# A change to a kernel

A Trainium2 kernel in raw Bass. Each change is traced through the code before it is run; then its result is given, and at the end why.

## The inputs

From the reference program:

~~~python
D_MODEL = 1024
BATCH = 1
SEQ = 256
DEPTH = 2
DEC_BATCH = 8
DEC_SEQ = 8
PAST_LEN = 2048
PAGE_SIZE = 128
N_META = 16
MIX_WIDTH = D_MODEL
POOL_WIDTH = MIX_WIDTH // 2
CONV_WIDTH = MIX_WIDTH - POOL_WIDTH
POOL_WINDOWS = (2, 4, 8, 16)
N_POOL_GROUPS = len(POOL_WINDOWS)
POOL_GROUP = POOL_WIDTH // N_POOL_GROUPS
POOL_BUF = max(POOL_WINDOWS) - 1
CONV_KERNEL = 31
CONV_BUF = CONV_KERNEL - 1
IN_COLS = POOL_WIDTH + 2 * CONV_WIDTH
D_FF = ((8 * D_MODEL // 3 + 255) // 256) * 256
N_EXPERTS = 8
TOP_K = 2
EXPERT_FF = 7 * D_MODEL // 2
N_DENSE = (DEPTH + 1) // 2
N_MOE = DEPTH // 2
RMS_EPS = 1e-6
LN_EPS = 1e-5
kernel_name = 'hybrid_pool_conformer_conv_decoder_step'
_drawn_inputs = setup_inputs
def setup_inputs(seed: int = 0) -> dict:
    key = jax.random.key(seed)
    ks = jax.random.split(key, 24)
    f32 = jnp.float32
    def nrm(k, shape, scale):
        return jax.random.normal(k, shape, f32) * scale
    return {
        'x_prompt': nrm(ks[0], (BATCH, SEQ, D_MODEL), 1.0),
        'x_sample': nrm(ks[1], (DEC_BATCH, DEC_SEQ, D_MODEL), 1.0),
        'state_pool': nrm(ks[2], (DEPTH, DEC_BATCH, POOL_BUF, POOL_WIDTH), 1.0),
        'state_conv': nrm(ks[3], (DEPTH, DEC_BATCH, CONV_BUF, CONV_WIDTH), 0.5),
        'meta_tokens': nrm(ks[4], (N_META, D_MODEL), 1.0),
        'norm1_g': 1.0 + nrm(ks[5], (DEPTH, D_MODEL), 0.02),
        'w_in': nrm(ks[6], (DEPTH, D_MODEL, IN_COLS), D_MODEL ** -0.5),
        'pool_w': nrm(ks[7], (DEPTH, N_POOL_GROUPS, POOL_GROUP, POOL_GROUP), POOL_GROUP ** -0.5),
        'pool_scale': 1.0 + nrm(ks[8], (DEPTH, POOL_WIDTH), 0.02),
        'conv_dw_w': nrm(ks[9], (DEPTH, CONV_KERNEL, CONV_WIDTH), CONV_KERNEL ** -0.5),
        'conv_dw_b': nrm(ks[10], (DEPTH, CONV_WIDTH), 0.02),
        'conv_ln_g': 1.0 + nrm(ks[11], (DEPTH, CONV_WIDTH), 0.02),
        'conv_ln_b': nrm(ks[12], (DEPTH, CONV_WIDTH), 0.02),
        'conv_pw_w': nrm(ks[13], (DEPTH, CONV_WIDTH, CONV_WIDTH), CONV_WIDTH ** -0.5),
        'w_out': nrm(ks[14], (DEPTH, MIX_WIDTH, D_MODEL), MIX_WIDTH ** -0.5),
        'norm2_g': 1.0 + nrm(ks[15], (DEPTH, D_MODEL), 0.02),
        'ffn_w_gate': nrm(ks[16], (N_DENSE, D_MODEL, D_FF), D_MODEL ** -0.5),
        'ffn_w_up': nrm(ks[17], (N_DENSE, D_MODEL, D_FF), D_MODEL ** -0.5),
        'ffn_w_down': nrm(ks[18], (N_DENSE, D_FF, D_MODEL), D_FF ** -0.5),
        'router_w': nrm(ks[19], (N_MOE, D_MODEL, N_EXPERTS), D_MODEL ** -0.5),
        'moe_w_gate': nrm(ks[20], (N_MOE, N_EXPERTS, D_MODEL, EXPERT_FF), D_MODEL ** -0.5),
        'moe_w_up': nrm(ks[21], (N_MOE, N_EXPERTS, D_MODEL, EXPERT_FF), D_MODEL ** -0.5),
        'moe_w_down': nrm(ks[22], (N_MOE, N_EXPERTS, EXPERT_FF, D_MODEL), EXPERT_FF ** -0.5),
        'final_norm_g': 1.0 + nrm(ks[23], (D_MODEL,), 0.02),
    }
def setup_inputs(seed=0):
    import zlib
    import numpy as np
    out = dict(_drawn_inputs(seed))
    spreads = {}
    factors = {}
    for name, (base, spread) in spreads.items():
        noise = np.random.default_rng([zlib.crc32(name.encode()), seed]).standard_normal(out[name].shape)
        drawn = base * np.exp(spread * noise) if base else spread * noise
        out[name] = jnp.asarray(drawn.astype(out[name].dtype))
    for name, factor in factors.items():
        out[name] = (out[name] * factor).astype(out[name].dtype)
    return out
~~~

## The kernel

This version passes the check below. Parts that the changes do not touch are left out, as marked.

~~~python
from contextlib import ExitStack
import concourse.bass as bass
from concourse import mybir
F32 = mybir.dt.float32
F32R = mybir.dt.float32r
I32 = mybir.dt.int32
U32 = mybir.dt.uint32
ALU = mybir.AluOpType
ACT = mybir.ActivationFunctionType
AX_X = mybir.AxisListType.X
ds = bass.ds
P = 128
MM_BANKS = 6
RAW = 6
SPLIT = 3
SLOT = 2048
RSQRT_SEED = float(0x5F3759DF)
def hybrid_trunk(nc, x_prompt, x_sample, state_pool, state_conv, meta_tokens, norm1_g, w_in, pool_w,
                 pool_scale, conv_dw_w, conv_dw_b, conv_ln_g, conv_ln_b, conv_pw_w, w_out, norm2_g,
                 ffn_w_gate, ffn_w_up, ffn_w_down, router_w, moe_w_gate, moe_w_up, moe_w_down,
                 final_norm_g, y_prompt, y_sample, pool_p, conv_p, pool_s, conv_s):
    D = x_prompt.shape[2]
    SEQ, META = x_prompt.shape[1], meta_tokens.shape[0]
    DB, DS = x_sample.shape[0], x_sample.shape[1]
    L = w_in.shape[0]
    PW = state_pool.shape[3]
    CW = state_conv.shape[3]
    PB, CB = state_pool.shape[2], state_conv.shape[2]
    TAPS = conv_dw_w.shape[1]
    FF = ffn_w_gate.shape[2]
    NE = router_w.shape[2]
    EF = moe_w_gate.shape[3]
    KD = D // P
    TP = META + SEQ
    T = TP + DB * DS
    TT = T // 3
    KC = CW // P
    NG = PW // P
    NFT = FF // P
    WINDOWS = [2 << g for g in range(NG)]
    assert (L, KD, KC, NG, T % 3) == (2, 8, 4, 4, 0) and TT <= P
    PSEG, CSEG = PB + TP, CB + TP
    PS1, CS1 = PB + DS, CB + DS
    PEXT, CEXT = PSEG + DB * PS1, CSEG + DB * CS1
    HB = DB // 2
    WIN_ORDER = [2, 4, 3, 5, 0, 1]
    PE_TILES, DVE_TILE = (0, 2, 3), 1
    Y_ORDER = (1, 0, 2, 3)
    DIAG_TAPS = SLOT // P
    PE_TAPS = (TAPS, TAPS, TAPS - 6)
    DIAG_PARTS = [[(0, DIAG_TAPS), (DIAG_TAPS, n)] for n in PE_TAPS]
    N_DIAG = 2 * len(PE_TILES)
    S_DIAG, S_POOL_W, S_PW, S_OUT = 6, 6 + N_DIAG, 8 + N_DIAG, [(9 if i else 7) + N_DIAG + max(i - 1, 0) for i in range(4)]
    MIX_SLOTS = 12 + N_DIAG
    DOWN_PARTS = [[6, 6, 5, 5], [6, 6, 5, 5], [8, 8, 6], [8, 8, 6]]
    FFN_BASE = MIX_SLOTS
    N_GU = 2 * (FF // 256)
    DOWN_BASE = FFN_BASE + N_GU
    MIX_BASE = [0, DOWN_BASE + sum(len(x) for x in DOWN_PARTS)]
    MOE_BASE = MIX_BASE[1] + MIX_SLOTS
    NJ = EF // 512
    ES = 6 * NJ
    assert ES % RAW == 0
    NSEL = NE + 6
    def gate_slot(j):
        return 0 if j == 0 else 6 * j - 2
    def up_slot(j):
        return gate_slot(j) + 2
    def down_slot(j):
        return 6 * j + 8 if j < NJ - 1 else 6 * j + 4
    HALF_DONE = (5, KD - 1)
    GROUP = {}
    def plan(*names):
        for name in names:
            GROUP[name] = len(GROUP)
# ... lines 76 to 90 left out
    N_GROUPS = len(GROUP)
    with ExitStack() as ctx:
        def sem(name):
            return ctx.enter_context(nc.semaphore(name))
        def sb(name, shape, dt=F32, at=ctx):
            return at.enter_context(nc.sbuf_tensor(name, shape, dt))
# ... lines 97 to 102 left out
        before = sb("before", [P, P])
# ... lines 104 to 111 left out
        NG1, NG2, PSC, DWB, LNG, LNB = (0, KD), (16, KD), (32, NG), (40, KC), (48, KC), (56, KC)
        def col(l, which, k):
            c = which[0] + l * which[1] + k
            return params[:, c:c + 1]
        def tap(l, c, j):
            at = 64 + (l * KC + c) * TAPS + j
            return params[:, at:at + 1]
# ... lines 119 to 128 left out
        m_hi = sb("m_hi", [P, KD, T], F32R, mixer)
        m_lo = sb("m_lo", [P, KD, T], F32R, mixer)
# ... lines 131 to 179 left out
        POS = sb("POS", [TT, 3, NSEL], F32, moe)
        GT = sb("GT", [TT, 3, NSEL], F32, moe)
# ... lines 182 to 192 left out
        ps = ctx.enter_context(nc.psum_tensor("ps", [P, 8, 512], F32))
        SUM_BANK, TOKEN_SUMS = ps[:, 6, 0:T], ps[0:TT, 7, 0:3]
        G_, U_, T_, X0, X1, X2 = (ps[:, i, :] for i in (0, 1, 2, 5, 6, 7))
        D_ = ps[:, 3:5, :]
        landed = [sem(f"landed{i}") for i in range(RAW)]
        hi_done, lo_done, w_used = sem("hi_done"), sem("lo_done"), sem("w_used")
        mm_done, evac = sem("mm_done"), sem("evac")
# ... lines 200 to 206 left out
        m_hi_done = sem("m_hi_done")
        e_hi_done, e_lo_done, y_ready = sem("e_hi_done"), sem("e_lo_done"), sem("y_ready")
# ... lines 209 to 214 left out
        rw_landed, conv_step = sem("rw_landed"), sem("conv_step")
# ... lines 216 to 231 left out
        def h_group(i, k):
            return GROUP[[("x", k), ("wout", 0, k), ("down", k)][i]] + 1
        def token_pieces():
            out = []
            for name, start, n in (("meta", 0, META), ("prompt", META, SEQ), ("sample", TP, DB * DS)):
                at = start
                while at < start + n:
                    m = min(start + n, (at // TT + 1) * TT) - at
                    out.append((at // TT, at % TT, m, name, at - start))
                    at += m
            return out
        PIECES = token_pieces()
        SRC = {"meta": meta_tokens, "prompt": x_prompt[0], "sample": x_sample.rearrange("a b d -> (a b) d")}
        DST = {"prompt": y_prompt[0], "sample": y_sample.rearrange("a b d -> (a b) d")}
        def samples(ap):
            return ap.rearrange("p (b t) -> p b t", b=DB)
        def state_dsts(l):
            return [(pool_s[l].rearrange("b r d -> (b r) d"), DB * PB),
                    (conv_s[l, 0:HB].rearrange("b r d -> (b r) d"), DB * PB),
                    (conv_s[l, HB:DB].rearrange("b r d -> (b r) d"), DB * PB),
                    (pool_p[l, 0], PB), (conv_p[l, 0], CB)]
        SUMS = {name: i for i, name in enumerate(
            [("norm", 0), ("spread norm", 0), ("mean", 0), ("var", 0), ("spread var", 0), ("norm", 1),
             ("norm", 2), ("spread norm", 2), ("mean", 1), ("var", 1), ("spread var", 1)])}
        def raw_slot(i):
            return raw[:, i % RAW, :]
        def blk(w, k0, nk, c0, nc_):
            return w[k0 * P:(k0 + nk) * P, c0:c0 + nc_].rearrange("(k p) n -> p k n", p=P), nk, nc_
# ... lines 260 to 278 left out
        SLOTS = dense_slots()
        assert len(SLOTS) == MOE_BASE
        def slot_size(n):
            return SLOTS[n][1] * SLOTS[n][2]
        def is_diag(n):
            return n < MOE_BASE and isinstance(SLOTS[n][0], tuple)
        def loads(n):
            return 16 * sum(not is_diag(m) for m in range(n % RAW, n + 1, RAW))
        DIAG = {MIX_BASE[l] + S_DIAG + k: (l, k) for l in range(L) for k in range(N_DIAG)}
# ... lines 288 to 313 left out
        DENSE_USED, W_BASE = dense_used()
        PASS_USED = [None] * ES
# ... lines 316 to 319 left out
        W_PASS = PASS_USED.count(None)
        N_W = 0
# ... lines 322 to 325 left out
        def wait_used_dense(eng, n):
            s, v = DENSE_USED[n]
            eng.wait_ge(s, v)
        def wait_used_pass(eng, p, i):
            s, per, v = PASS_USED[i % ES]
            if i < 0:
                v -= per
            eng.wait_ge(s, p * per + v)
        def parts(n, size=SLOT):
            return raw[:, n % RAW, 0:size], w_hi[:, n % SPLIT, 0:size], w_lo[:, n % SPLIT, 0:size]
# ... lines 336 to 354 left out
        def split_lo_dense(dve, n):
            r, hi, lo = parts(n, slot_size(n))
            if is_diag(n):
                dve.wait_ge(lo_done, n)
                dve.sem_inc(lo_done, 1)
                return
            dve.wait_ge(hi_done, n + 1)
            nc.vector.tensor_tensor(lo, r, hi.bitcast(F32), ALU.subtract).then_inc(lo_done, 1)
        def split_hi_pass(act, p, i):
            n = MOE_BASE + i
            r, hi, _ = parts(n)
            act.wait_ge(landed[n % RAW], p * (16 * ES // RAW) + loads(n))
            wait_used_pass(act, p, i - SPLIT)
            nc.scalar.activation(hi, r, ACT.Copy).then_inc(hi_done, 1)
        def split_lo_pass(dve, p, i):
            r, hi, lo = parts(MOE_BASE + i)
            dve.wait_ge(hi_done, p * ES + (MOE_BASE + i + 1))
            nc.vector.tensor_tensor(lo, r, hi.bitcast(F32), ALU.subtract).then_inc(lo_done, 1)
        block = ctx.enter_context(nc.Block())
        @block.sync
        def _(sp):
            def reuse(n):
                sp.wait_ge(lo_done, n - RAW + 1)
# ... lines 378 to 425 left out
            def link(ins):
                step[0] += 1
                ins.then_inc(pool_step, 1)
                pool.wait_ge(pool_step, step[0])
# ... lines 430 to 443 left out
            def squares(i):
                if i:
                    pool.wait_ge(sums_done, SUMS[("norm", i - 1)] + 1)
                for k in range(KD):
                    pool.wait_ge(evac, h_group(i, k))
                    if k == 0:
                        link(nc.gpsimd.tensor_tensor(sqs, h[:, 0, :], h[:, 0, :], ALU.mult))
                        continue
                    link(nc.gpsimd.tensor_tensor(sq, h[:, k, :], h[:, k, :], ALU.mult))
                    link(nc.gpsimd.tensor_tensor(sqs, sqs, sq, ALU.add))
                pool.sem_inc(sq_ready, 1)
            def diagonals(l, k):
                n = MIX_BASE[l] + S_DIAG + k
                (_, _, c, a), taps, _ = SLOTS[n]
                if k == 0:
                    pool.wait_ge(tap_hi_done, 1)
                wait_used_dense(pool, n - SPLIT)
                at = (l * KC + c) * TAPS + a
                nc.gpsimd.tensor_tensor(
                    w_hi[:, n % SPLIT, 0:taps * P].rearrange("p (k n) -> p k n", k=taps),
                    ident[:].unsqueeze(1).broadcast_to([P, taps, P]),
                    tap_hi[:, at:at + taps].bitcast(F32).unsqueeze(2).broadcast_to([P, taps, P]), ALU.mult
                ).then_inc(diag_hi_done, 1)
# ... lines 467 to 526 left out
            def fold(x, out):
                n = 2 * NE
                while n > 2:
                    n //= 2
                    link(nc.gpsimd.tensor_tensor(x[:, :, 0:n], x[:, :, 0:n], x[:, :, n:2 * n], ALU.add))
                link(nc.gpsimd.tensor_tensor(out, x[:, :, 0], x[:, :, 1], ALU.add))
# ... lines 533 to 563 left out
        def splitter(eng, split):
            at = [0]
            def to(n):
                while at[0] <= min(n, MOE_BASE - 1):
                    split(eng, at[0])
                    at[0] += 1
            return to, at
        FU = FF // 256
        LOOPS = FU // 3
        GU0 = GROUP[("gu", 0, 0)]
        def gu_bank(uu, x):
            return ps[:, (GU0 + 4 * uu + x) % MM_BANKS, 0:T]
        def split_hi_gu(act, i, s):
            r, hi, _ = parts(FFN_BASE + s)
            act.wait_ge(landed[(FFN_BASE + s) % RAW], i * 16 + loads(FFN_BASE + s))
            act.wait_ge(mm_done, i * 12 + (GU0 + 2 * (s - SPLIT + 1)))
            nc.scalar.activation(hi, r, ACT.Copy).then_inc(hi_done, 1)
        def split_lo_gu(dve, i, s):
            r, hi, lo = parts(FFN_BASE + s)
            dve.wait_ge(hi_done, i * 6 + (FFN_BASE + s + 1))
            nc.vector.tensor_tensor(lo, r, hi.bitcast(F32), ALU.subtract).then_inc(lo_done, 1)
        @block.scalar
        def _(act):
            split_to, split_at = splitter(act, split_hi_dense)
            step = [0]
            for (at, n), w in ((NG1, norm1_g), (NG2, norm2_g), (PSC, pool_scale), (DWB, conv_dw_b),
                               (LNG, conv_ln_g), (LNB, conv_ln_b)):
                act.dma_start(par_rows[at:at + L * n, :], w.rearrange("l (k p) -> (l k) p", p=P)
# ... lines 592 to 594 left out
            def x_hi_parts(i, l, which, ks=range(KD)):
                for k in ks:
                    if k == 0:
                        act.wait_ge(evac, max(h_group(i, 0), GROUP[("params",)] + 1))
                    act.wait_ge(evac, h_group(i, k))
                    nc.scalar.activation(x_hi[:, k, :], h[:, k, :], ACT.Copy, scale=col(l, which, k)
                                         ).then_inc(x_hi_done, 1)
            def mixer_layer(l):
                b = MIX_BASE[l]
                if l == 0:
                    x_hi_parts(0, 0, NG1)
                split_to(b + 2)
                for half in (0, 1):
                    split_to(b + 3 + 2 * half)
                    for i in (0, 1):
                        c = 2 * half + i
# ... lines 611 to 613 left out
                    act.wait_ge(ext_zero, l + 1)
                    for q, c in enumerate(PE_TILES):
                        if c // 2 == half:
                            act.wait_ge(v_done, 8 * l + 2 * c + 1)
# ... lines 618 to 621 left out
                for g in range(NG):
                    split_to(b + S_DIAG + N_DIAG - NG + min(g + 1, NG - 1))
                    if g == 0:
                        act.wait_ge(mm_done, GROUP[("win", l, 2 * WIN_ORDER[-1] + 1)] + 1)
                    if g == NG - 1:
                        split_to(b + S_POOL_W)
                    act.wait_ge(pooled, NG * l + g + 1)
                    nc.scalar.activation(x_hi[:, 4 + g, :], y_pool[:, g, :], ACT.Copy).then_inc(pooled_hi, 1)
                split_to(b + S_OUT[0])
                for c in range(KC):
                    act.wait_ge(ln_centred, KC * l + c + 1)
                    nc.scalar.activation(z[:, c, :], y[:, c, :], ACT.Square).then_inc(ln_sq, 1)
                for g in range(NG):
                    act.wait_ge(mm_done, GROUP[("pool", l, g)] + 1)
                    nc.scalar.activation(m_hi[:, g, :], ps[:, GROUP[("pool", l, g)] % MM_BANKS, 0:T], ACT.Copy,
                                         scale=col(l, PSC, g)).then_inc(m_hi_done, 1)
                split_to(b + S_PW + 1)
                for c in range(KC):
                    act.wait_ge(ln_scaled, KC * l + c + 1)
                    step[0] += 1
                    nc.scalar.activation(z[:, c, :], y[:, c, :], ACT.Silu, scale=col(l, LNG, c), bias=col(l, LNB, c)
                                         ).then_inc(act_step, 1)
                    act.wait_ge(act_step, step[0])
                    nc.scalar.activation(x_hi[:, c, :], z[:, c, :], ACT.Copy).then_inc(ln_act, 1)
                for m in range(KC):
                    act.wait_ge(mm_done, GROUP[("pw", l, m)] + 1)
                    nc.scalar.activation(m_hi[:, NG + m, :], ps[:, GROUP[("pw", l, m)] % MM_BANKS, 0:T], ACT.Copy
                                         ).then_inc(m_hi_done, 1)
                for s in range(4):
                    split_to(b + S_PW + 2 + s)
                    if l == 0:
                        x_hi_parts(1, 0, NG2, (2 * s, 2 * s + 1))
            split_to(0)
            mixer_layer(0)
            def gate_up(i, uu, split):
                u = i * 3 + uu
                split(2 * uu + 2)
                for x in (0, 1):
                    act.wait_ge(gate_scaled, u * 2 + (x + 1))
                    nc.scalar.activation(gs[:, x, :], gs[:, x, :], ACT.Silu).then_inc(silu_done, 1)
                split(2 * uu + 3)
                for x in (0, 1):
                    act.wait_ge(f_ready, u * 2 + (x + 1))
                    nc.scalar.activation(f_hi[:, ds(u * 2 + x, 1), :], us[:, x:x + 1, :], ACT.Copy
                                         ).then_inc(f_hi_done, 1)
# ... lines 667 to 670 left out
            for uu in range(FU - 3 * LOOPS):
                gate_up(LOOPS, uu, lambda s: split_to(FFN_BASE + 6 * LOOPS + s))
            n = DOWN_BASE
            for c, ks in enumerate(DOWN_PARTS):
                for _ in ks:
                    split_to(n + 2)
                    n += 1
                x_hi_parts(2, 1, NG1, (2 * c, 2 * c + 1))
            mixer_layer(1)
            def token_squares(tiles, ready, done):
                for t, i in tiles:
                    ready(t, i)
                    cols = slice(512 * i, 512 * (i + 1))
                    nc.scalar.activation(hn[:, t, cols], yt[:, t, cols], ACT.Square, accum_out=nt[0:TT, t, 2 + i:3 + i]
                                         ).then_inc(done, 1)
# ... lines 686 to 693 left out
            def gathered_hi(p):
                act.wait_ge(gather_done, p * 2 + 2)
                for i, x in enumerate((X0, X1)):
                    nc.scalar.activation(xg_hi[:, 4 * i:4 * i + 4, :], x.rearrange("p (k s) -> p k s", k=4), ACT.Copy
                                         ).then_inc(xg_hi_done, 1)
            def out_hi(p):
                act.wait_ge(d_done, p + 1)
                act.wait_ge(selt_read, p * 2 + 2)
                act.wait_ge(comb_read, p * 6 + 1)
                for i in (0, 1):
                    nc.scalar.activation(o_hi[:, 512 * i:512 * (i + 1)], D_[:, i, :], ACT.Copy, scale=slot_gate[:, 0:1]
                                         ).then_inc(o_hi_done, 1)
# ... lines 706 to 739 left out
        def _(dve):
            split_to, split_at = splitter(dve, split_lo_dense)
            step = [0]
            def link(ins):
                step[0] += 1
                ins.then_inc(dve_step, 1)
                dve.wait_ge(dve_step, step[0])
            def bank(name):
                return ps[:, GROUP[name] % MM_BANKS, :]
            def made(name):
                dve.wait_ge(mm_done, GROUP[name] + 1)
            def rsqrt(a, yy, tt):
                link(nc.vector.tensor_scalar(yy.bitcast(I32), a.bitcast(I32), 1, None, ALU.logical_shift_right))
                link(nc.vector.tensor_scalar(yy.bitcast(I32), yy.bitcast(I32), -1.0, RSQRT_SEED, ALU.mult, ALU.add))
                for _ in range(3):
                    link(nc.vector.tensor_tensor(tt, yy, yy, ALU.mult))
                    link(nc.vector.scalar_tensor_tensor(tt, tt, -0.5, a, ALU.mult, ALU.mult))
                    link(nc.vector.scalar_tensor_tensor(yy, tt, 1.5, yy, ALU.add, ALU.mult))
            def rstd_from_sum(name, n, eps):
                dve.wait_ge(sums_done, SUMS[name] + 1)
                link(nc.vector.tensor_scalar(nrm_a, SUM_BANK, 1.0 / n, eps, ALU.mult, ALU.add))
                dve.sem_inc(sums_read, 1)
                rsqrt(nrm_a, rstd[:], nrm_t)
            def rstd_by_token(name, n, eps):
                dve.wait_ge(sums_done, SUMS[name] + 1)
                link(nc.vector.tensor_scalar(nt[0:TT, :, 0], TOKEN_SUMS, 1.0 / n, eps, ALU.mult, ALU.add))
                dve.sem_inc(sums_read, 1)
                rsqrt(nt[0:TT, :, 0], nt[0:TT, :, 1], nt[0:TT, :, 2])
                nc.vector.tensor_tensor(spread_in.rearrange("p (t n) -> p t n", t=3),
                                        ident[0:TT, 0:TT].unsqueeze(1).broadcast_to([TT, 3, TT]),
                                        nt[0:TT, :, 1:2].broadcast_to([TT, 3, TT]), ALU.mult
                                        ).then_inc(factors_done, 1)
            def x_lo_parts(i, l, which, ks=range(KD)):
                for k in ks:
                    dve.wait_ge(x_hi_done, KD * i + k + 1)
                    nc.vector.scalar_tensor_tensor(x_lo[:, k, :], h[:, k, :], col(l, which, k),
                                                   x_hi[:, k, :].bitcast(F32), ALU.mult, ALU.subtract
                                                   ).then_inc(x_lo_done, 1)
            for k in range(KD):
                made(("x", k))
                nc.vector.tensor_copy(h[:, k, :], bank(("x", k))[:, 0:T]).then_inc(evac, 1)
            split_to(0)
            made(("params",))
            n_par = 64 + L * KC * TAPS
            nc.vector.tensor_copy(params[:], bank(("params",))[:, 0:n_par]).then_inc(evac, 1)
            dve.wait_ge(evac, GROUP[("params",)] + 1)
            def mixer_layer(l):
                b = MIX_BASE[l]
                def conv(chains, taps):
                    for j in taps:
                        for c, pr in chains:
                            if pr:
                                src, dst = conv_ext[:, c, j:j + TP], y[:, c, 0:TP]
                            else:
                                src = samples(conv_ext[:, c, CSEG:CEXT])[:, :, j:j + DS]
                                dst = samples(y[:, c, TP:T])
                            if j == (PE_TAPS[-1] if pr and c == PE_TILES[-1] else 0):
                                ins = nc.vector.tensor_scalar(dst, src, tap(l, c, j), col(l, DWB, c), ALU.mult, ALU.add)
                            else:
                                dve.wait_ge(conv_step, conv_n[0] - len(chains) + 1)
                                ins = nc.vector.scalar_tensor_tensor(dst, src, tap(l, c, j), dst, ALU.mult, ALU.add)
                            ins.then_inc(conv_step, 1)
                            conv_n[0] += 1
                OWN = [(DVE_TILE, True), (DVE_TILE, False), (PE_TILES[0], False)]
                OTHERS = [(PE_TILES[1], False), (PE_TILES[2], False)]
                if l == 0:
                    x_lo_parts(0, 0, NG1)
                split_to(b + 1)
                if l == 0:
                    dve.wait_ge(rw_landed, 16)
                    for k in range(KD):
                        nc.vector.tensor_scalar(rwg[:, k, :], rw[:, k, :], col(1, NG2, k), None, ALU.mult).then_inc(rwg_done, 1)
                split_to(b + 2)
                rstd_by_token(("norm", 2 * l), D, 1e-6)
                split_to(b + 3)
                dve.wait_ge(sums_done, SUMS[("spread norm", 2 * l)] + 1)
                link(nc.vector.tensor_copy(rstd[:], SUM_BANK))
                dve.sem_inc(sums_read, 1)
                for half in (0, 1):
                    s0 = 2 * half
                    split_to(b + s0 + 2)
                    if half:
                        conv(OWN, range(0, 4))
                    for i in (0, 1):
                        g = ("win", l, 2 * WIN_ORDER[s0] + i)
                        made(g)
                        nc.vector.scalar_tensor_tensor(z[:, i, :], bank(g)[:, 0:T], 0.5, rstd[:], ALU.mult, ALU.mult
                                                       ).then_inc(evac, 1)
                    split_to(b + s0 + 3)
                    if half:
                        conv(OWN, range(4, 8))
                    for i in (0, 1):
                        g = ("win", l, 2 * WIN_ORDER[s0 + 1] + i)
                        made(g)
                        link(nc.vector.tensor_tensor(z[:, 2 + i, :], bank(g)[:, 0:T], rstd[:], ALU.mult))
                        dve.sem_inc(z_scaled, 1)
                        dve.sem_inc(evac, 1)
                    if half == 0:
                        made(("past_pool", l))
                        nc.vector.tensor_copy(
                            pool_ext[:, :, PSEG:PEXT].rearrange("p g (b t) -> p g b t", b=DB)[:, :, :, 0:PB],
                            bank(("past_pool", l))[:, 0:NG * DB * PB].rearrange("p (g b t) -> p g b t", g=NG, b=DB)
                        ).then_inc(evac, 1)
                        for i in (0, 1):
                            made(("past_conv", l, i))
                            nc.vector.tensor_copy(
                                conv_ext[:, 2 * i:2 * i + 2, CSEG:CEXT].rearrange("p g (b t) -> p g b t", b=DB)[:, :, :, 0:CB],
                                bank(("past_conv", l, i))[:, 0:2 * DB * CB].rearrange("p (g b t) -> p g b t", g=2, b=DB)
                            ).then_inc(evac, 1)
                        dve.wait_ge(ext_zero, l + 1)
                    for i in (0, 1):
                        c = 2 * half + i
                        dve.wait_ge(tanh_done, KC * l + c + 1)
                        nc.vector.scalar_tensor_tensor(conv_ext[:, c, CB:CSEG], z[:, 2 + i, 0:TP], 1.0, z[:, i, 0:TP],
                                                       ALU.add, ALU.mult).then_inc(v_done, 1)
                        nc.vector.scalar_tensor_tensor(samples(conv_ext[:, c, CSEG:CEXT])[:, :, CB:CS1],
                                                       samples(z[:, 2 + i, TP:T]), 1.0, samples(z[:, i, TP:T]),
                                                       ALU.add, ALU.mult).then_inc(v_done, 1)
                    dve.wait_ge(v_done, 8 * l + 4 * (half + 1))
                    dve.wait_ge(evac, GROUP[("past_conv", l, 1)] + 1)
                    for q, c in enumerate(PE_TILES):
                        if c // 2 == half:
                            dve.wait_ge(e_hi_done, len(PE_TILES) * l + q + 1)
                            nc.vector.tensor_tensor(e_lo[:, q, :], conv_ext[:, c, 0:CSEG], e_hi[:, q, :].bitcast(F32),
                                                    ALU.subtract).then_inc(e_lo_done, 1)
                def pool_in(s):
                    for i in (0, 1):
                        g = 2 * WIN_ORDER[s] + i
                        made(("win", l, g))
                        link(nc.vector.tensor_tensor(pool_ext[:, g, PB:PSEG], bank(("win", l, g))[:, 0:TP],
                                                     rstd[:, 0:TP], ALU.mult))
                        nc.vector.tensor_tensor(samples(pool_ext[:, g, PSEG:PEXT])[:, :, PB:PS1],
                                                samples(bank(("win", l, g))[:, TP:T]), samples(rstd[:, TP:T]),
                                                ALU.mult).then_inc(evac, 1)
                def conv_from_pe(c):
                    made(("conv", l, c))
                    if c == PE_TILES[-1]:
                        link(nc.vector.tensor_tensor(y[:, c, 0:TP], bank(("conv", l, c))[:, 0:TP], y[:, c, 0:TP], ALU.add))
                    else:
                        link(nc.vector.tensor_scalar(y[:, c, 0:TP], bank(("conv", l, c))[:, 0:TP], col(l, DWB, c), None,
                                                     ALU.add))
                    dve.sem_inc(evac, 1)
                    dve.sem_inc(y_ready, 1)
                if l == 0:
                    dve.wait_ge(tap_hi_done, 1)
                    nc.vector.tensor_tensor(tap_lo[:], params[:, 64:], tap_hi[:].bitcast(F32), ALU.subtract
                                            ).then_inc(tap_lo_done, 1)
                for p in (4, 5):
                    split_to(b + p + 2)
                    conv(OWN, range(4 * p - 8, 4 * p - 4))
                    pool_in(p)
                conv(OWN, range(16, TAPS))
                dve.wait_ge(conv_step, conv_n[0])
                dve.sem_inc(y_ready, 1)
                split_to(b + S_POOL_W - 1)
                conv_from_pe(PE_TILES[0])
                conv(OTHERS, range(PE_TAPS[-1]))
                dve.wait_ge(conv_step, conv_n[0])
                conv(OTHERS + [(PE_TILES[-1], True)], range(PE_TAPS[-1], TAPS))
                dve.wait_ge(conv_step, conv_n[0])
                conv_from_pe(PE_TILES[1])
                def pooled_low(g):
                    dve.wait_ge(pooled_hi, NG * l + g + 1)
                    nc.vector.tensor_tensor(x_lo[:, 4 + g, :], y_pool[:, g, :], x_hi[:, 4 + g, :].bitcast(F32),
                                            ALU.subtract).then_inc(pooled_lo, 1)
                for g in range(NG - 1):
                    pooled_low(g)
                conv_from_pe(PE_TILES[2])
                split_to(b + S_POOL_W)
                pooled_low(NG - 1)
                dve.wait_ge(sums_done, SUMS[("mean", l)] + 1)
                for c in range(KC):
                    nc.vector.scalar_tensor_tensor(y[:, c, :], SUM_BANK, -1.0 / CW, y[:, c, :], ALU.mult, ALU.add
                                                   ).then_inc(ln_centred, 1)
                dve.wait_ge(ln_centred, KC * (l + 1))
                dve.sem_inc(sums_read, 1)
                for c in (0, 2):
                    dve.wait_ge(ln_sq, KC * l + c + 2)
                    nc.vector.tensor_tensor(z[:, c, :], z[:, c, :], z[:, c + 1, :], ALU.add).then_inc(sq_pair, 1)
                dve.wait_ge(sq_pair, 2 * l + 2)
                nc.vector.tensor_tensor(z[:, 0, :], z[:, 0, :], z[:, 2, :], ALU.add).then_inc(sq_sum, 1)
                split_to(b + S_PW - 1)
                rstd_by_token(("var", l), CW, 1e-5)
                def pool_out_low(groups):
                    for g in groups:
                        dve.wait_ge(m_hi_done, KD * l + g + 1)
                        nc.vector.scalar_tensor_tensor(m_lo[:, g, :], bank(("pool", l, g))[:, 0:T], col(l, PSC, g),
                                                       m_hi[:, g, :].bitcast(F32), ALU.mult, ALU.subtract).then_inc(evac, 1)
                pool_out_low((0, 1))
                dve.wait_ge(sums_done, SUMS[("spread var", l)] + 1)
                for c in range(KC):
                    nc.vector.tensor_tensor(y[:, c, :], y[:, c, :], SUM_BANK, ALU.mult).then_inc(ln_scaled, 1)
                pool_out_low((2, 3))
                split_to(b + S_PW + 1)
                for c in range(KC):
                    dve.wait_ge(ln_act, KC * l + c + 1)
                    nc.vector.tensor_tensor(x_lo[:, c, :], z[:, c, :], x_hi[:, c, :].bitcast(F32), ALU.subtract
                                            ).then_inc(ln_lo, 1)
                dve.sem_inc(sums_read, 1)
                for m in range(KC):
                    name = ("pw", l, m)
                    dve.wait_ge(m_hi_done, KD * l + NG + m + 1)
                    nc.vector.tensor_tensor(m_lo[:, NG + m, :], bank(name)[:, 0:T], m_hi[:, NG + m, :].bitcast(F32),
                                            ALU.subtract).then_inc(evac, 1)
                for s in range(4):
                    split_to(b + S_PW + 2 + s)
                    if l == 0 and s:
                        x_lo_parts(1, 0, NG2, (2 * s - 2, 2 * s - 1))
                    for i in (0, 1):
                        m = 2 * s + i
                        made(("wout", l, m))
                        nc.vector.tensor_tensor(h[:, m, :], h[:, m, :], bank(("wout", l, m))[:, 0:T], ALU.add
                                                ).then_inc(evac, 1)
                    if l == 1 and m in HALF_DONE:
                        i = HALF_DONE.index(m)
                        for t in range(3):
                            made(("htok", t, i))
                            nc.vector.tensor_copy(yt[:, t, 512 * i:512 * (i + 1)], bank(("htok", t, i))[0:TT, :]
                                                  ).then_inc(evac, 1)
                if l == 0:
                    x_lo_parts(1, 0, NG2, (KD - 2, KD - 1))
                    new_states(0)
            def new_states(l):
                for i, (_, rows) in enumerate(state_dsts(l)):
                    made(("state", l, i))
                    nc.vector.tensor_copy(state_io[0:rows, i, :], bank(("state", l, i))[0:rows, :]).then_inc(evac, 1)
            conv_n = [0]
            mixer_layer(0)
            rstd_from_sum(("norm", 1), D, 1e-6)
            def gate_up(i, uu, split):
                u = i * 3 + uu
                split(2 * uu + 2)
                for x in (0, 1):
                    dve.wait_ge(mm_done, u * 4 + (GU0 + x + 1))
                    nc.vector.tensor_tensor(gs[:, x, :], gu_bank(uu, x), rstd[:], ALU.mult).then_inc(gate_scaled, 1)
                dve.wait_ge(gate_scaled, u * 2 + 2)
                dve.sem_inc(evac, 2)
                split(2 * uu + 3)
                for x in (0, 1):
                    dve.wait_ge(mm_done, u * 4 + (GU0 + x + 3))
                    nc.vector.tensor_tensor(us[:, x, :], gu_bank(uu, 2 + x), rstd[:], ALU.mult).then_inc(evac, 1)
                dve.wait_ge(evac, u * 4 + (GU0 + 4))
                for x in (0, 1):
                    dve.wait_ge(silu_done, u * 2 + (x + 1))
                    nc.vector.tensor_tensor(us[:, x, :], us[:, x, :], gs[:, x, :], ALU.mult).then_inc(f_ready, 1)
                for x in (0, 1):
                    dve.wait_ge(f_hi_done, u * 2 + (x + 1))
                    nc.vector.tensor_tensor(f_lo[:, ds(u * 2 + x, 1), :], us[:, x:x + 1, :],
                                            f_hi[:, ds(u * 2 + x, 1), :].bitcast(F32), ALU.subtract
                                            ).then_inc(f_lo_done, 1)
            with dve.Fori(0, LOOPS) as i:
# ... lines 991 to 993 left out
            for uu in range(FU - 3 * LOOPS):
                gate_up(LOOPS, uu, lambda s: split_to(FFN_BASE + 6 * LOOPS + s))
            n = DOWN_BASE
            for c, ks in enumerate(DOWN_PARTS):
                for part in range(len(ks)):
                    split_to(n + 2)
                    n += 1
                    if part == 1 and c:
                        x_lo_parts(2, 1, NG1, (2 * c - 2, 2 * c - 1))
                for i in (0, 1):
                    name = ("down", 2 * c + i)
                    made(name)
                    hh = h[:, 2 * c + i, :]
                    nc.vector.tensor_tensor(hh, hh, bank(name)[:, 0:T], ALU.add).then_inc(evac, 1)
            x_lo_parts(2, 1, NG1, (KD - 2, KD - 1))
            mixer_layer(1)
            def rstd_tokens():
                link(nc.vector.tensor_tensor(nt[0:TT, :, 3], nt[0:TT, :, 3], nt[0:TT, :, 2], ALU.add))
                link(nc.vector.tensor_scalar(nt[0:TT, :, 0], nt[0:TT, :, 3], 1.0 / D, 1e-6, ALU.mult, ALU.add))
                rsqrt(nt[0:TT, :, 0], nt[0:TT, :, 1], nt[0:TT, :, 2])
            def over_experts(ap):
                return ap.unsqueeze(2).broadcast_to([TT, 3, NE])
# ... lines 1016 to 1027 left out
            dve.wait_ge(top_done, 2)
            nc.vector.tensor_tensor(gt[:, :, 0], top[:, :, 1], top[:, :, 0], ALU.subtract).then_inc(gap_done, 1)
            for t in range(3):
                nc.vector.max_index(out=top_i[:, t, :], in_max=top[:, t, :], in_values=lg[:, t, :]).then_inc(top_done, 1)
# ... lines 1032 to 1048 left out
            def select(p):
                for t in range(3):
                    nc.vector.tensor_scalar(sel[:, t, :], iota_slot[0:TT, :], POS[:, t, ds(p, 1)], None, ALU.is_equal
                                            ).then_inc(sel_ready, 1)
            select(0)
            for t in range(3):
                dve.wait_ge(hn_hi_done, t + 1)
                nc.vector.scalar_tensor_tensor(hn_lo[:, t, :], hn[:, t, :], nt[0:TT, t, 1:2], hn_hi[:, t, :].bitcast(F32),
                                               ALU.mult, ALU.subtract).then_inc(hn_lo_done, 1)
            dve.wait_ge(exp_done, 1)
            link(nc.vector.tensor_scalar(gt[:, :, 2], gt[:, :, 1], 1.0, None, ALU.add))
# ... lines 1060 to 1073 left out
            def gathered_lo(p):
                for i, x in enumerate((X0, X1)):
                    dve.wait_ge(xg_hi_done, p * 2 + (i + 1))
                    nc.vector.tensor_tensor(xg_lo[:, 4 * i:4 * i + 4, :], x.rearrange("p (k s) -> p k s", k=4),
                                            xg_hi[:, 4 * i:4 * i + 4, :].bitcast(F32), ALU.subtract).then_inc(xg_lo_done, 1)
            def out_lo(p):
                for i in (0, 1):
                    dve.wait_ge(o_hi_done, p * 2 + (i + 1))
                    cols = slice(512 * i, 512 * (i + 1))
                    nc.vector.scalar_tensor_tensor(o_lo[:, cols], D_[:, i, :], slot_gate[:, 0:1],
                                                   o_hi[:, cols].bitcast(F32), ALU.mult, ALU.subtract).then_inc(o_lo_done, 1)
            def add_outputs(p, parts_):
                for i in parts_:
                    t, half = divmod(i, 2)
                    dve.wait_ge(comb_done, p * 6 + (i + 1))
                    cols = yt[:, t, 512 * half:512 * (half + 1)]
                    nc.vector.tensor_tensor(cols, cols, (X0, X1, X2)[i % 3][0:TT, :], ALU.add).then_inc(comb_read, 1)
            def hidden(c):
                dve.wait_ge(u_done, c + 1)
                dve.wait_ge(e_silu, c + 2)
                dve.wait_ge(t_done, c + 1)
                nc.vector.tensor_tensor(act_f[:], act_s[:], U_, ALU.mult).then_inc(e_f, 1)
            def expert_pass(p):
                def after(i):
                    for j in range(NJ):
# ... lines 1099 to 1101 left out
                        if i == (up_slot(0) + 1 if j == 0 else down_slot(j - 1) + 1):
                            dve.wait_ge(ft_hi_done, c + 1)
                            nc.vector.tensor_tensor(ft_lo[:], T_.rearrange("p (k s) -> p k s", k=4),
                                                    ft_hi[:].bitcast(F32), ALU.subtract).then_inc(ft_lo_done, 1)
                    if i == 0:
                        out_lo(p)
# ... lines 1108 to 1143 left out
        def _(pe):
            def bank(name):
                return ps[:, GROUP[name] % MM_BANKS, :]
            def group(name):
                q = GROUP[name]
                if q >= MM_BANKS:
                    pe.wait_ge(evac, q - MM_BANKS + 1)
                return ps[:, q % MM_BANKS, :]
            def mm3(out, a_hi, a_lo, b_hi, b_lo, start, stop):
                nc.tensor.matmul(out, a_hi, b_hi, start=start, stop=False)
                nc.tensor.matmul(out, a_hi, b_lo, start=False, stop=False)
                return nc.tensor.matmul(out, a_lo, b_hi, start=False, stop=stop)
            def dense_slot(n, ncol):
                size = slot_size(n)
                _, hi, lo = parts(n, size)
                return (x.rearrange("p (k n) -> p k n", n=ncol) for x in (hi, lo))
            def sums(name, rhs, ready, count):
                i = SUMS[name]
                if i:
                    pe.wait_ge(sums_read, i)
                for c, x in enumerate(rhs):
                    pe.wait_ge(ready, count(c))
                    ins = nc.tensor.matmul(SUM_BANK, ones[:], x, start=(c == 0), stop=(c == len(rhs) - 1))
                ins.then_inc(sums_done, 1)
            def token_sums(name, x, ready, count):
                if SUMS[name]:
                    pe.wait_ge(sums_read, SUMS[name])
                pe.wait_ge(ready, count)
                for t in range(3):
                    ins = nc.tensor.matmul(TOKEN_SUMS[:, t:t + 1], x[:, TT * t:TT * (t + 1)], ones[:, 0:1],
                                           start=True, stop=True)
                ins.then_inc(sums_done, 1)
            def spread(name, n):
                pe.wait_ge(sums_read, SUMS[name])
                pe.wait_ge(factors_done, n)
                nc.tensor.matmul(SUM_BANK, ones[0:TT, :], spread_in, start=True, stop=True).then_inc(sums_done, 1)
            pe.wait_ge(consts, 1)
            pe.wait_ge(x_landed, 16 * len(PIECES))
# ... lines 1182 to 1189 left out
            for l in range(L):
                for c in range(KC):
                    o = 64 + (l * KC + c) * TAPS
                    ins = nc.tensor.transpose(out[:, o:o + TAPS], dw_rows[:, l, P * c:P * (c + 1)], ident[0:TAPS, 0:TAPS])
            ins.then_inc(mm_done, 1)
            def project(name_of, n, i, ncol, k_ready):
                out = group(name_of)
                hi, lo = dense_slot(n, ncol)
                nk = slot_size(n) // ncol
                for k in range(nk):
                    if k_ready:
                        k_ready(k)
                    cols = slice(P * i, P * (i + 1))
                    ins = mm3(out[:, 0:T], hi[:, k, cols], lo[:, k, cols], x_hi[:, k, :], x_lo[:, k, :],
                              k == 0, k == nk - 1)
                ins.then_inc(mm_done, 1)
            def split_ready(n):
                pe.wait_ge(lo_done, n + 1)
            def mixer_layer(l):
                b = MIX_BASE[l]
                def w_in_slot(s):
                    split_ready(b + s)
                    for i in (0, 1):
                        ready = (lambda k: pe.wait_ge(x_lo_done, KD * 2 * l + k + 1)) if s == 0 and i == 0 else None
                        project(("win", l, 2 * WIN_ORDER[s] + i), b + s, i, 256, ready)
# ... lines 1215 to 1236 left out
                def mean_of(c):
                    pe.wait_ge(y_ready, KC * l + Y_ORDER.index(c) + 1)
                    return nc.tensor.matmul(SUM_BANK, ones[:], y[:, c, :], start=(c == Y_ORDER[0]), stop=(c == Y_ORDER[-1]))
                diag_taps = sum(PE_TAPS) * l
                for q, c in enumerate(PE_TILES):
                    out = group(("conv", l, c))
                    pe.wait_ge(e_lo_done, len(PE_TILES) * l + q + 1)
                    for k, (first, end) in enumerate(DIAG_PARTS[q]):
                        n = b + S_DIAG + 2 * q + k
# ... lines 1246 to 1268 left out
                def logits(k):
                    pe.wait_ge(evac, GROUP[("wout", 1, k)] + 1)
                    if k == 0:
                        pe.wait_ge(rwg_done, KD)
                        pe.wait_ge(sums_read, SUMS[("spread var", 1)] + 1)
                    for t in range(3):
                        ins = nc.tensor.matmul(ps[0:TT, 6, NE * t:NE * (t + 1)], h[:, k, TT * t:TT * (t + 1)],
                                               rwg[:, k, :], start=(k == 0 and t == 0), stop=(k == KD - 1 and t == 2))
                    return ins
                def w_out_tile(s, i, ks):
                    out = group(("wout", l, 2 * s + i))
                    hi, lo = dense_slot(b + S_OUT[s], 256)
                    for k in ks:
                        if s == 0:
                            pe.wait_ge(evac, GROUP[("pool", l, k) if k < NG else ("pw", l, k - NG)] + 1)
                        cols = slice(P * i, P * (i + 1))
                        ins = mm3(out[:, 0:T], hi[:, k, cols], lo[:, k, cols], m_hi[:, k, :], m_lo[:, k, :],
                                  k == 0, k == KD - 1)
                    return ins
# ... lines 1288 to 1329 left out
            def gate_up(i, uu):
                u = i * 3 + uu
                for s in (0, 1):
                    pe.wait_ge(lo_done, u * 2 + (FFN_BASE + s + 1))
                    hi, lo = dense_slot(FFN_BASE + 2 * uu + s, 256)
                    for x in (0, 1):
                        pe.wait_ge(evac, u * 4 + (GU0 + 2 * s + x - MM_BANKS + 1))
                        for k in range(KD):
                            cols = slice(P * x, P * (x + 1))
                            ins = mm3(gu_bank(uu, 2 * s + x), hi[:, k, cols], lo[:, k, cols], x_hi[:, k, :], x_lo[:, k, :],
                                      k == 0, k == KD - 1)
                        ins.then_inc(mm_done, 1)
# ... lines 1342 to 1374 left out
            def gather(p, half):
                pe.wait_ge(sel_ready, p * 3 + 3)
                for m in range(4 * half, 4 * half + 4):
                    for t in range(3):
                        for src in (hn_hi, hn_lo):
                            ins = nc.tensor.matmul((X0, X1)[half][:, P * (m % 4):P * (m % 4 + 1)],
                                                   src[:, t, P * m:P * (m + 1)], sel[:, t, :],
                                                   start=(t == 0 and src is hn_hi), stop=(t == 2 and src is hn_lo))
                ins.then_inc(gather_done, 1)
            def combine(p, outputs):
                pe.wait_ge(o_lo_done, p * 2 + 2)
                pe.wait_ge(selt_read, p * 2 + 2)
                for i in outputs:
                    t, half = divmod(i, 2)
                    pe.wait_ge(comb_read, p * 6 + max(i - 1, 1))
                    for o in (o_hi, o_lo):
                        ins = nc.tensor.matmul((X0, X1, X2)[i % 3][0:TT, :], sel_t[:, TT * t:TT * (t + 1)],
                                               o[:, 512 * half:512 * (half + 1)], start=(o is o_hi), stop=(o is o_lo))
                    ins.then_inc(comb_done, 1)
            def expert_pass(p):
                def hidden(j, slot0, out, done):
                    for half in (0, 1):
                        i = slot0 + half
                        pe.wait_ge(lo_done, p * ES + (MOE_BASE + i + 1))
                        _, hi, lo = (x.rearrange("p (k n) -> p k n", k=4) for x in parts(MOE_BASE + i))
                        for k in range(4):
                            kk = 4 * half + k
                            ins = mm3(out, xg_hi[:, kk, :], xg_lo[:, kk, :], hi[:, k, :], lo[:, k, :], kk == 0, kk == 7)
                        ins.then_inc(done if half else w_used, 1)
# ... lines 1404 to 1458 left out
_INS = ['x_prompt', 'x_sample', 'state_pool', 'state_conv', 'meta_tokens', 'norm1_g', 'w_in', 'pool_w', 'pool_scale',
        'conv_dw_w', 'conv_dw_b', 'conv_ln_g', 'conv_ln_b', 'conv_pw_w', 'w_out', 'norm2_g', 'ffn_w_gate', 'ffn_w_up',
        'ffn_w_down', 'router_w', 'moe_w_gate', 'moe_w_up', 'moe_w_down', 'final_norm_g']
def kernel(**inputs):
# ... lines 1463 to 1468 left out
    for name in _INS:
        a = _np.ascontiguousarray(inputs[name])
        arrays[f"in_{name}_dram"] = a
        args.append(nc.dram_tensor(f"in_{name}_dram", a.shape, _mybir.dt.from_np(a.dtype), kind="ExternalInput").ap())
# ... lines 1473 to 1477 left out
    for i, shape in enumerate(outs):
        args.append(nc.dram_tensor(f"out_{i}_dram", tuple(shape), _mybir.dt.float32, kind="ExternalOutput").ap())
# ... lines 1480 to 1483 left out
~~~

## The check

Each version is built for the chip and then run in the instruction-level simulator with its race detector on. The run must end, and the outputs must be finite and agree with the reference within bounds. A version can fail by a data race, a semaphore race, a deadlock, NaN or inf, wrong values, a read of memory that it has not written, or a refusal by the build. The simulator fills memory that was never written with NaN and refuses most reads of bytes that still belong to an earlier tile. The race detector takes semaphore waits and drains, with what follows from them, as order. Queue order serves between TensorE's matmuls and transposes, except in the row-tile case below; on another engine it does not order a compute instruction's write after an earlier compute instruction's read, whatever the distance. It also counts as data races, when nothing orders them, two engines on one PSUM bank and 32-partition quadrant, reads included; two matmuls from different row tiles of one tiling mode into one bank and quadrant; and two Pool instructions in which different Q7 cores both read or both write the same 16 partitions, the cores being counted from each operand's start partition. A wait on an engine's compute instruction covers its earlier compute instructions. Most reads of SBUF or PSUM bytes last written under another tensor's name are refused, padding included.

## Change 1, to the kernel above

~~~diff
--- before.py
+++ after.py
@@ -893,20 +893,21 @@
                 dve.sem_inc(y_ready, 1)
                 split_to(b + S_POOL_W - 1)
                 conv_from_pe(PE_TILES[0])
-                conv(OTHERS, range(PE_TAPS[-1]))
-                dve.wait_ge(conv_step, conv_n[0])
-                conv(OTHERS + [(PE_TILES[-1], True)], range(PE_TAPS[-1], TAPS))
-                dve.wait_ge(conv_step, conv_n[0])
-                conv_from_pe(PE_TILES[1])
                 def pooled_low(g):
                     dve.wait_ge(pooled_hi, NG * l + g + 1)
                     nc.vector.tensor_tensor(x_lo[:, 4 + g, :], y_pool[:, g, :], x_hi[:, 4 + g, :].bitcast(F32),
                                             ALU.subtract).then_inc(pooled_lo, 1)
-                for g in range(NG - 1):
+                conv(OTHERS, range(PE_TAPS[-1]))
+                dve.wait_ge(conv_step, conv_n[0])
+                conv_from_pe(PE_TILES[1])
+                for g in (0, 1):
                     pooled_low(g)
+                conv(OTHERS + [(PE_TILES[-1], True)], range(PE_TAPS[-1], TAPS))
+                dve.wait_ge(conv_step, conv_n[0])
                 conv_from_pe(PE_TILES[2])
+                pooled_low(2)
                 split_to(b + S_POOL_W)
-                pooled_low(NG - 1)
+                pooled_low(3)
                 dve.wait_ge(sums_done, SUMS[("mean", l)] + 1)
                 for c in range(KC):
                     nc.vector.scalar_tensor_tensor(y[:, c, :], SUM_BANK, -1.0 / CW, y[:, c, :], ALU.mult, ALU.add
@@ -918,24 +919,22 @@
                     nc.vector.tensor_tensor(z[:, c, :], z[:, c, :], z[:, c + 1, :], ALU.add).then_inc(sq_pair, 1)
                 dve.wait_ge(sq_pair, 2 * l + 2)
                 nc.vector.tensor_tensor(z[:, 0, :], z[:, 0, :], z[:, 2, :], ALU.add).then_inc(sq_sum, 1)
-                split_to(b + S_PW - 1)
                 rstd_by_token(("var", l), CW, 1e-5)
-                def pool_out_low(groups):
-                    for g in groups:
-                        dve.wait_ge(m_hi_done, KD * l + g + 1)
-                        nc.vector.scalar_tensor_tensor(m_lo[:, g, :], bank(("pool", l, g))[:, 0:T], col(l, PSC, g),
-                                                       m_hi[:, g, :].bitcast(F32), ALU.mult, ALU.subtract).then_inc(evac, 1)
-                pool_out_low((0, 1))
+                split_to(b + S_OUT[0])
                 dve.wait_ge(sums_done, SUMS[("spread var", l)] + 1)
                 for c in range(KC):
                     nc.vector.tensor_tensor(y[:, c, :], y[:, c, :], SUM_BANK, ALU.mult).then_inc(ln_scaled, 1)
-                pool_out_low((2, 3))
-                split_to(b + S_PW + 1)
+                for g in range(NG):
+                    dve.wait_ge(m_hi_done, KD * l + g + 1)
+                    nc.vector.scalar_tensor_tensor(m_lo[:, g, :], bank(("pool", l, g))[:, 0:T], col(l, PSC, g),
+                                                   m_hi[:, g, :].bitcast(F32), ALU.mult, ALU.subtract).then_inc(evac, 1)
+                split_to(b + S_PW)
                 for c in range(KC):
                     dve.wait_ge(ln_act, KC * l + c + 1)
                     nc.vector.tensor_tensor(x_lo[:, c, :], z[:, c, :], x_hi[:, c, :].bitcast(F32), ALU.subtract
                                             ).then_inc(ln_lo, 1)
                 dve.sem_inc(sums_read, 1)
+                split_to(b + S_PW + 1)
                 for m in range(KC):
                     name = ("pw", l, m)
                     dve.wait_ge(m_hi_done, KD * l + NG + m + 1)
~~~

### Trace

1. The hunks, in order.
 - Hunk 1, Vector queue in `mixer_layer`: `conv_from_pe(PE_TILES[1])` moves ahead of the second conv call. `pooled_low(0)` and `pooled_low(1)` also move ahead of it. `pooled_low(2)` goes after `conv_from_pe(PE_TILES[2])`. Touches `y`, `x_lo[:, 4+g]`, `conv_step`, `evac`, `y_ready`, `pooled_lo`.
 - Hunk 2: the split up to `S_PW - 1` moves after `rstd_by_token` and is named `S_OUT[0]`. All four pool-output lows move after the `ln_scaled` loop. The split to `S_PW + 1` is cut in two around the `ln_lo` loop. Touches `lo_done`, `evac`, `m_lo`, `ln_scaled`, `ln_lo`, `sums_read`.

2. Constants. `PE_TILES = (0, 2, 3)`, so `N_DIAG` = 6, `S_DIAG` = 6, `S_POOL_W` = 12 and `S_PW` = 14. `S_OUT` for i = 0 is 7+6+0 = 13, then 15, 16, 17. `PE_TAPS` = (31, 31, 25). T = 16+256+64 = 336 and TP = 272, so sample columns are 272 to 335. `S_OUT[0]` equals `S_PW - 1`, so the renamed split target is the same slot.

3. Do counted semaphores keep their meaning for order? `evac` is posted in the order conv 0, conv 2, conv 3, pool 0..3, pw 0..3, both before and after the change. `pooled_lo` still goes g = 0, 1, 2, 3. `y_ready` still goes tile 1, tile 0, tile 2, tile 3, matching `Y_ORDER = (1, 0, 2, 3)`. The order of counts therefore holds; whether each tile is finished when its count is posted is a separate question.

4. What writes tile 2 of `y`? `OTHERS = [(PE_TILES[1], False), (PE_TILES[2], False)]` is [(2, False), (3, False)]. The False branch sets `dst = samples(y[:, c, TP:T])`, so these chains write columns 272 to 335 of tiles 2 and 3. Tap 0 is the `tensor_scalar` with bias. Each later tap does `scalar_tensor_tensor(dst, src, tap, dst, mult, add)`, a read-modify-write of the same columns.

5. Running the moved calls for l = 0.
 - `conv(OTHERS, range(PE_TAPS[-1]))` runs taps 0 to 24 of both sample chains.
 - `dve.wait_ge(conv_step, conv_n[0])` drains them.
 - `conv_from_pe(2)` writes y[:, 2, 0:272] from its bank, then runs `dve.sem_inc(y_ready, 1)`, taking `y_ready` to 3.
 - `pooled_low(0)` and `pooled_low(1)` follow.
 - `conv(OTHERS + [(PE_TILES[-1], True)], range(25, 31))` then runs. Its chain list still begins with (2, False), so taps 25, 26, ... 30 rewrite y[:, 2, 272:336] six more times.
 In the old order the third count came after tap 30; now it comes six taps before the tile is complete.

6. Who consumes the third count? `mean_of(c)` does `pe.wait_ge(y_ready, KC * l + Y_ORDER.index(c) + 1)`. For c = 2 and l = 0 this is 0+2+1 = 3. Then `nc.tensor.matmul(SUM_BANK, ones[:], y[:, c, :], ...)` reads all 336 columns of tile 2, sample columns included. For l = 1 the wait is 7, posted at the same early point.

7. Does anything else order that read against taps 25 to 30? On the Vector side, only `pooled_hi` (a ScalarE count) and `conv_step` (its own) are waited on between the count and the rewrites, so nothing makes Vector wait for the matmul. On the TensorE side the printed wait is `y_ready` alone. The architecture page of the Trainium skill says that engines run in parallel and meet only through semaphores. The callers of `mean_of` fall in left-out lines. A caller placed behind a `pooled_lo` count of 3 or a `lo_done` count covering slot 12 would supply an order, because those are posted after tap 30. No printed line does so, and the per-tile wait is the only stated guard. As printed, a TensorE read and a Vector write of the same SBUF bytes are unordered.

8. Does tile 3 have the same fault? `conv_from_pe(3)` comes after the second call and after `dve.wait_ge(conv_step, conv_n[0])`, so both its prompt taps 25..30 and its samples are done when `y_ready` reaches 4. Tile 3 closes there.

9. Is the conv step wait still right for the longer chain list? With three chains the first instruction waits for `conv_n[0] - 3 + 1`, already met because a full wait preceded the call. From tap 26 on, each instruction waits until its own chain's previous count is in. The prompt chain of tile 3 opens with the bias form at j = 25, since `j == (PE_TAPS[-1] if pr and c == PE_TILES[-1] else 0)`. Nothing is read unwritten.

10. Can the earlier `pooled_low(0)` and `pooled_low(1)` deadlock? They wait for `pooled_hi` 1 and 2. ScalarE gets there after splitting slots b+9 and b+10 and after the last `win` group. The Vector queue has already passed `split_to(b + S_POOL_W - 1)`, and no printed wait on that path needs tap 25 or later. `split_hi_dense` is left out in part. No cycle shows.

11. Can moving pool lows 0 and 1 behind `("spread var", l)` deadlock? TensorE would have to need those `evac` posts before the spread. `w_out_tile` waits on pool and pw groups, and pw needs `ln_lo`, which itself follows the spread. The spread matmul waits only for `sums_read` and `factors_done`, both from `rstd_by_token`, which still precedes the wait. No cycle shows in the printed lines; the plan order of groups is left out.

12. Splits 13, 14 and 15. Slot 13's low now follows `rstd_by_token`; its high part is issued by ScalarE at `split_to(b + S_OUT[0])`, before any `ln_sq`. Slot 14 is split before the `ln_lo` loop, ahead of pw. Slot 15 is split after that loop. ScalarE's high for 15 waits on a dense use three slots back, slot 12, the pool weights, whose inputs are all posted earlier. `sums_read` is posted at the same program place relative to the `SUM_BANK` reads, after `ln_act` for all four tiles. This closes.

13. Weighing. Hunk 2 shows no fault. In hunk 1 the third `y_ready` count is posted while six accumulating taps still write y[:, 2, 272:336], and the mean matmul guarded by that count reads those columns. This would also give a wrong mean on sample tokens, but the unordered access would be met first by the race detector. The remaining doubt is the unseen place of the `mean_of(2)` call. The forecast is a data race on `y` between TensorE and Vector.

Verdict before the run: it fails with a data race (chance of passing: 9 in 100).

### Result

The version failed with a data race.

~~~text
RaceCondition: Single-core race (core 0)
READ(y) without proper synchronization with prior op WRITE(y) which is DVE instruction #233, but this READ is only synchronized with DVE instructions through #221.
Prior Instruction I-3226 : DVE TensorScalarPtr wait:S[conv_step]>=150 out=[dt.float32@y_set+944:[[1344, 128], [1, 64]]] in=[dt.float32@conv_ext_set+1542:[[2424, 128], [38, 8], [1, 8]], dt.float32@params_set+154:[[312, 128], [1, 1]], dt.float32@y_set+944:[[1344, 128], [1, 64]]] op0=AluOpType.mult reverse0=False op1=AluOpType.add reverse1=False apply_transpose=False is_tensor_scalar_addr=False is_scalar_tensor_tensor=True is_tensor_tensor_scan=False negate_second_output=False  update:S[conv_step]++1
Current Instruction I-5737 :  PE Matmult wait:S[y_ready]>=3 out=[dt.float32@ps_set+3072:[[4096, 128], [1, 336]]] in=[dt.float32@y_set+672:[[1344, 128], [1, 336]], dt.float32@ones_set:[[128, 128], [1, 128]]] start_tensor_calc=False stop_tensor_calc=False tile_size=(128, 128) tile_position=(0, 0) 
  Fi
~~~

## Trying a fix

Steps 5 to 7 found this. DVE #233, at `y_set+944` with `params_set+154`, is tap 28 of tile 2's sample chain, and I-5737 is its mean matmul behind `y_ready>=3`. A repair must finish both sample chains before `conv_from_pe(PE_TILES[1])`. The message is cut after "Fi".

~~~diff
--- before.py
+++ after.py
@@ -898,10 +898,10 @@
                     nc.vector.tensor_tensor(x_lo[:, 4 + g, :], y_pool[:, g, :], x_hi[:, 4 + g, :].bitcast(F32),
                                             ALU.subtract).then_inc(pooled_lo, 1)
-                conv(OTHERS, range(PE_TAPS[-1]))
+                conv(OTHERS, range(TAPS))
                 dve.wait_ge(conv_step, conv_n[0])
                 conv_from_pe(PE_TILES[1])
                 for g in (0, 1):
                     pooled_low(g)
-                conv(OTHERS + [(PE_TILES[-1], True)], range(PE_TAPS[-1], TAPS))
+                conv([(PE_TILES[-1], True)], range(PE_TAPS[-1], TAPS))
                 dve.wait_ge(conv_step, conv_n[0])
                 conv_from_pe(PE_TILES[2])
~~~

All 31 sample taps now precede the full wait and the third count, and the later call writes only tile 3. The total stays 62 + 6 = 68 steps; the lone prompt chain waits for its previous step each time. The early pooled lows stay. The main risk is a hidden deadlock from hunk 2's later pool lows if TensorE needs them before the variance spread; the original order makes that unlikely. Chance of passing: 88 in 100.

The patched version passed the check.

The run confirms that finishing tile 2's samples before the third count closes the fault; the pass is the simulator's, not a chip's. "A repair must finish both sample chains" is too strong: only tile 2's had to end, and only before the third `y_ready` count. "Each time" misses the opening bias form, which has no wait. The patch cures, but the third count waits for twelve more tap instructions. The deadlock estimate rested on left-out lines.

## Why change 1 failed

The deciding rule is in the code: `mean_of(c)` takes a `y_ready` count to mean that all columns of the tile are whole. Before the change, `conv_from_pe(PE_TILES[1])` stood behind the second conv call and its `dve.wait_ge(conv_step, conv_n[0])`, which protected the read. A chip would be exposed too: the architecture page of the Trainium skill calls unsynchronised access to the same memory a real hazard. No run showed a wrong mean for sample tokens; the check stopped at the race.

The trace in hindsight. The forecast was right, and steps 5 and 6 decided it. One detail of step 1 is wrong: pool-output lows 2 and 3 already followed the `ln_scaled` loop, so only lows 0 and 1 move behind it, as step 11 has it. Step 7 left one doubt, a caller of `mean_of` behind a later count; the message settles it, since the read was ordered only through an earlier Vector instruction than the racing write. Steps 10, 11 and 12 rest partly on left-out lines (`pooled`, the group plan, `split_hi_dense`). Step 10 says that `split_hi_dense` is left out in part; no line of its definition is printed. The patched version keeps the moved splits and pool lows, so no fault appeared there in that run.

To carry over. When a call that posts a ready count is moved across other writes, list every later write to the tile that count covers, including chains that fill other columns, and compare them with the columns the reader takes.
